# Paired attention units in shared score banks, a three-deep activation store ring, and reordered work in the expert-U phase

A Trainium2 kernel in raw Bass, reviewed for correctness before it was run.

## The reference

~~~python
import math
import jax, jax.numpy as jnp
from jax import lax
import numpy as np
D_MODEL = 1024
BATCH = 1
SEQ = 256
DEPTH = 1
GRID_W = 64
N_DIFF_HEADS = 4
DIFF_HEAD_DIM = 64
DIFF_V_DIM = 2 * DIFF_HEAD_DIM
ROPE_THETA = 500000.0
ROPE_DIM = DIFF_HEAD_DIM // 4
Q_BLOCK = 128
N_NA_HEADS = 8
NA_HEAD_DIM = 64
NA_KR_MAX = 8
NA_KC = 16
A_QK_W = N_DIFF_HEADS * 2 * DIFF_HEAD_DIM
A_V_W = N_DIFF_HEADS * DIFF_V_DIM
B_W = N_NA_HEADS * NA_HEAD_DIM
IN_W = 2 * A_QK_W + A_V_W + 3 * B_W + 2 * D_MODEL
PEER_HEADS = 8
PEER_N_KEYS = 128
PEER_N_EXPERTS = PEER_N_KEYS * PEER_N_KEYS
PEER_QUERY_DIM = 256
PEER_TOPK = 16
PEER_TOKEN_BLOCK = 128
EPS = 1e-6
kernel_name = "hybrid_diffattn_natten_peer_block"
def rmsnorm(x, g):
    xf = x.astype(jnp.float32)
    y = xf * lax.rsqrt(jnp.mean(xf * xf, axis=-1, keepdims=True) + EPS)
    return (y * g.astype(jnp.float32)).astype(x.dtype)
def rope_tables(seq_len):
    inv_freq = ROPE_THETA ** (-jnp.arange(0, ROPE_DIM, 2, dtype=jnp.float32) / ROPE_DIM)
    ang = jnp.arange(seq_len, dtype=jnp.float32)[:, None] * inv_freq[None, :]
    return jnp.cos(ang), jnp.sin(ang)
def apply_partial_rope(x, cos, sin):
    xr, xp = x[..., :ROPE_DIM], x[..., ROPE_DIM:]
    half = ROPE_DIM // 2
    x1, x2 = xr[..., :half], xr[..., half:]
    c, s = cos.astype(x.dtype), sin.astype(x.dtype)
    rot = jnp.concatenate([x1 * c - x2 * s, x2 * c + x1 * s], axis=-1)
    return jnp.concatenate([rot, xp], axis=-1)
def differential_attention(q, k, v, lam, lam_init, subln_g):
    B, S, _ = v.shape
    H, d = N_DIFF_HEADS, DIFF_HEAD_DIM
    q = q.reshape(B, S, H, 2, d).transpose(0, 2, 3, 1, 4)
    k = k.reshape(B, S, H, 2, d).transpose(0, 2, 3, 1, 4)
    v = v.reshape(B, S, H, DIFF_V_DIM).transpose(0, 2, 1, 3)
    cos, sin = rope_tables(S)
    q = apply_partial_rope(q, cos, sin) * (d ** -0.5)
    k = apply_partial_rope(k, cos, sin)
    n_blocks = S // Q_BLOCK
    qb = q.reshape(B, H, 2, n_blocks, Q_BLOCK, d).transpose(3, 0, 1, 2, 4, 5)
    lam_v = lam.astype(v.dtype)
    def block(q_blk):
        s = jnp.einsum('bhmqd,bhmkd->bhmqk', q_blk, k).astype(jnp.float32)
        p = jax.nn.softmax(s, axis=-1).astype(v.dtype)
        a = p[:, :, 0] - lam_v * p[:, :, 1]
        return jnp.einsum('bhqk,bhkv->bhqv', a, v)
    o = lax.map(block, qb)
    o = o.transpose(1, 0, 3, 2, 4).reshape(B, S, H, DIFF_V_DIM)
    o = rmsnorm(o, subln_g) * (1.0 - lam_init)
    return o.reshape(B, S, H * DIFF_V_DIM)
def neighbourhood_attention(q, k, v, rpb):
    B, S, _ = q.shape
    H, d = N_NA_HEADS, NA_HEAD_DIM
    rows = S // GRID_W
    kr = min(NA_KR_MAX, rows)
    def to_grid(t):
        return t.reshape(B, rows, GRID_W, H, d).transpose(0, 3, 1, 2, 4)
    qg = to_grid(q) * (d ** -0.5)
    kg, vg = to_grid(k), to_grid(v)
    cols = jnp.arange(GRID_W)
    col_start = jnp.clip(cols - NA_KC // 2, 0, GRID_W - NA_KC)
    col_idx = col_start[:, None] + jnp.arange(NA_KC)[None, :]
    col_bias_idx = col_idx - cols[:, None] + (NA_KC - 1)
    def row_block(r):
        rs = jnp.clip(r - kr // 2, 0, rows - kr)
        k_rows = lax.dynamic_slice_in_dim(kg, rs, kr, axis=2)
        v_rows = lax.dynamic_slice_in_dim(vg, rs, kr, axis=2)
        k_nb = k_rows[:, :, :, col_idx, :]
        v_nb = v_rows[:, :, :, col_idx, :]
        q_r = lax.dynamic_index_in_dim(qg, r, axis=2, keepdims=False)
        row_bias_idx = rs + jnp.arange(kr) - r + (NA_KR_MAX - 1)
        bias = rpb[:, row_bias_idx[:, None, None], col_bias_idx[None, :, :]]
        bias = bias.transpose(0, 2, 1, 3)
        s = jnp.einsum('bhcd,bhicjd->bhcij', q_r, k_nb) + bias[None]
        s = s.astype(jnp.float32).reshape(B, H, GRID_W, kr * NA_KC)
        p = jax.nn.softmax(s, axis=-1).astype(v.dtype).reshape(B, H, GRID_W, kr, NA_KC)
        return jnp.einsum('bhcij,bhicjd->bhcd', p, v_nb)
    o = lax.map(row_block, jnp.arange(rows))
    return o.transpose(1, 0, 3, 2, 4).reshape(B, S, H * d)
def peer_ffn(x, w_query, sub_keys, expert_u, expert_v):
    B, S, D = x.shape
    TB, PH, K = PEER_TOKEN_BLOCK, PEER_HEADS, PEER_TOPK
    xt = x.reshape(B * S // TB, TB, D)
    def block(xb):
        q = (xb @ w_query).reshape(TB, PH, 2, PEER_QUERY_DIM // 2)
        s = jnp.einsum('thpd,hpkd->thpk', q, sub_keys).astype(jnp.float32)
        v_half, i_half = lax.top_k(s, K)
        cand = v_half[:, :, 0, :, None] + v_half[:, :, 1, None, :]
        cidx = i_half[:, :, 0, :, None] * PEER_N_KEYS + i_half[:, :, 1, None, :]
        top_s, pos = lax.top_k(cand.reshape(TB, PH, K * K), K)
        idx = jnp.take_along_axis(cidx.reshape(TB, PH, K * K), pos, axis=-1)
        g = jax.nn.softmax(top_s, axis=-1).astype(xb.dtype)
        u = expert_u[idx]
        a = jax.nn.gelu(jnp.einsum('td,thkd->thk', xb, u), approximate=False)
        return jnp.einsum('thk,thkd->td', g * a, expert_v[idx])
    return lax.map(block, xt).reshape(B, S, D)
def setup_inputs(seed: int = 0) -> dict:
    key = jax.random.key(seed)
    ks = jax.random.split(key, 20)
    f32 = jnp.float32
    nrm = lambda k, shape, scale: jax.random.normal(k, shape, f32) * scale
    return {
        "x": nrm(ks[0], (BATCH, SEQ, D_MODEL), 1.0),
        "w_in": nrm(ks[1], (DEPTH, D_MODEL, IN_W), D_MODEL ** -0.5),
        "w_proj_a": nrm(ks[2], (DEPTH, A_V_W, D_MODEL), A_V_W ** -0.5),
        "w_proj_b": nrm(ks[3], (DEPTH, B_W, D_MODEL), B_W ** -0.5),
        "w_out": nrm(ks[4], (DEPTH, D_MODEL, D_MODEL), D_MODEL ** -0.5),
        "norm_mix": 1.0 + nrm(ks[5], (DEPTH, D_MODEL), 0.02),
        "norm_ffn": 1.0 + nrm(ks[6], (DEPTH, D_MODEL), 0.02),
        "norm_final": 1.0 + nrm(ks[7], (D_MODEL,), 0.02),
        "lambda_q1": nrm(ks[8], (DEPTH, DIFF_HEAD_DIM), 0.1),
        "lambda_k1": nrm(ks[9], (DEPTH, DIFF_HEAD_DIM), 0.1),
        "lambda_q2": nrm(ks[10], (DEPTH, DIFF_HEAD_DIM), 0.1),
        "lambda_k2": nrm(ks[11], (DEPTH, DIFF_HEAD_DIM), 0.1),
        "diff_subln": 1.0 + nrm(ks[12], (DEPTH, DIFF_V_DIM), 0.02),
        "na_rpb": nrm(ks[13], (DEPTH, N_NA_HEADS, 2 * NA_KR_MAX - 1, 2 * NA_KC - 1), 0.1),
        "peer_w_query": nrm(ks[14], (DEPTH, D_MODEL, PEER_HEADS * PEER_QUERY_DIM), D_MODEL ** -0.5),
        "peer_sub_keys": nrm(ks[15], (DEPTH, PEER_HEADS, 2, PEER_N_KEYS, PEER_QUERY_DIM // 2), (PEER_QUERY_DIM // 2) ** -0.5),
        "peer_u": nrm(ks[16], (DEPTH, PEER_N_EXPERTS, D_MODEL), D_MODEL ** -0.5),
        "peer_v": nrm(ks[17], (DEPTH, PEER_N_EXPERTS, D_MODEL), 0.5),
    }
def reference(x, w_in, w_proj_a, w_proj_b, w_out, norm_mix, norm_ffn, norm_final,
              lambda_q1, lambda_k1, lambda_q2, lambda_k2, diff_subln, na_rpb,
              peer_w_query, peer_sub_keys, peer_u, peer_v):
    split_points = list(np.cumsum([A_QK_W, A_QK_W, A_V_W, B_W, B_W, B_W, D_MODEL])[:])
    h = x
    for l in range(DEPTH):
        lam_init = 0.8 - 0.6 * math.exp(-0.3 * l)
        lam = (jnp.exp(jnp.sum(lambda_q1[l].astype(jnp.float32) * lambda_k1[l].astype(jnp.float32)))
               - jnp.exp(jnp.sum(lambda_q2[l].astype(jnp.float32) * lambda_k2[l].astype(jnp.float32)))
               + lam_init)
        n = rmsnorm(h, norm_mix[l])
        proj = n @ w_in[l]
        qa, ka, va, qb, kb, vb, ga, gb = jnp.split(proj, split_points, axis=-1)
        y_a = differential_attention(qa, ka, va, lam, lam_init, diff_subln[l])
        y_b = neighbourhood_attention(qb, kb, vb, na_rpb[l])
        merged = (jax.nn.sigmoid(ga) * (y_a @ w_proj_a[l])
                  + jax.nn.sigmoid(gb) * (y_b @ w_proj_b[l]))
        h = h + merged @ w_out[l]
        h = h + peer_ffn(rmsnorm(h, norm_ffn[l]), peer_w_query[l], peer_sub_keys[l],
                         peer_u[l], peer_v[l])
    return rmsnorm(h, norm_final)
_drawn_inputs = setup_inputs
def setup_inputs(seed=0):
    import zlib
    import numpy as np
    out = dict(_drawn_inputs(seed))
    spreads = {}
    factors = {'norm_final': 2.866, 'lambda_k1': 4.413, 'lambda_q2': 4.713}
    for name, (base, spread) in spreads.items():
        noise = np.random.default_rng([zlib.crc32(name.encode()), seed]).standard_normal(out[name].shape)
        drawn = base * np.exp(spread * noise) if base else spread * noise
        out[name] = __import__('jax').numpy.asarray(drawn.astype(out[name].dtype))
    for name, factor in factors.items():
        out[name] = (out[name] * factor).astype(out[name].dtype)
    return out
~~~

## The kernel before

This version passed the check below.

Parts that the change does not touch are left out, as marked.

~~~python
from contextlib import ExitStack
import numpy as np
import concourse.bass as bass
from concourse import mybir
F32 = mybir.dt.float32
F32R = mybir.dt.float32r
U32 = mybir.dt.uint32
ALU = mybir.AluOpType
ACT = mybir.ActivationFunctionType
AX_X = mybir.AxisListType.X
P = 128
T = 256
TB = T // P
D = 1024
C = D // P
DH = 64
HA = 4
HB = 8
GRID_W, KC, KR_MAX = 64, 16, 8
ROWS = T // GRID_W
PH, NK, TOPK = 8, 128, 16
HP = PH * 2
EPS = 1e-6
LAM_INIT = 0.8 - 0.6 * float(np.exp(-0.0))
SCALE = DH ** -0.5
SINK = -3.0e38
MASKED = -1.0e30
T_QA, T_KA, T_VA = 0, HA, 2 * HA
T_QB = 3 * HA
T_KB, T_VB = T_QB + 4, T_QB + 8
T_GATE = T_QB + 12
T_PROJ = T_GATE + 16
T_OUT = T_PROJ + C
T_QUERY = T_OUT + C
T_U = T_QUERY + HP
NE_TILES = NK
T_V = T_U + NE_TILES
T_END = T_V + NE_TILES
RAW = 4
RING = 4
STORE_LAG = 5
LEAD = 3
UNROLL = 8
BY_BLOCK = 3
UNITS_A, UNITS_B = 8, 8
SLOT_A, SLOT_B = T_QB, T_GATE + 1
DVE_FRONT = (1, T_QUERY + 3)
ROPE_AT = {5: (0, 0), 6: (0, 1), 9: (1, 0), 10: (1, 1)}
BIAS_PARTS = 8
HALF_ROT = DH // 8
ROTATED = [(d + HALF_ROT) % (2 * HALF_ROT) if d < 2 * HALF_ROT else d for d in range(32)]
WARM = 12
N_COL = 2 * C + 1
WHOLE_LAG = 2
HALF = C // 2
RCOL_AT = 6
Y_AT = {T_GATE + 1: 0, T_GATE + 2: 1}
GTOK = 4
GSUB = 2
G_STEPS = (P - 16) // GTOK
G_FIRST = 41
G_LAST = G_FIRST + (G_STEPS - 1) // 3 * 8 + (G_STEPS - 1) % 3 * 3
ZERO_PARTS = 32
ZERO_COLS = NK * NK // ZERO_PARTS
HOTS = 4
DVE_LO = 16
EXP_AT = (11, 26)
TURN_AT = 39
LO_LEAD = 2
SCAN_LAG = 6
TINY = 1.0e-30
SHORT_X, SHORT_Y = 4, 4
N_CAND = SHORT_X * TOPK + (TOPK - SHORT_X) * SHORT_Y
APART = 16
NU = T - APART
GROUPS = 4
PER_GROUP = APART // GROUPS
DOTS_U = 12
RANKS_U = DOTS_U // GROUPS
DOT_TILES_U = (49, 55, 65, 68, 79, 84, 92, 97, 105, 111, 119, 124)
XROW_AT = 6
U_BUFS, V_BUFS = 4, 4
DOT_TILES = (10, 22, 38, 50)
DOT_GROUPS = (4, 7, 11, 14)
GELU_GROUPS = (2, 16)
SHARE_GROUPS = (3, 17)
ROW_TILES = (2, 9, 16, 23, 33, 39, 45, 51, 57, 63, 69, 75, 81, 87, 93, 99)
ROUND_TILES = (32, 56, 80, 104)
H_GROUP = 15
TAKE_GROUP = 28
PICK_TILE = 120
WIDE = 6
SLOT = P // GROUPS
# ... lines 94 to 101 left out
    k = at // 8 * 3 + at % 8 // 3
    return k if k < G_STEPS else None
CONST = {}
_at = 0
for _name, _n in (("ident", P), ("cos", T), ("sin", T), ("iota16", 16), ("mask", GRID_W), ("part", 1)):
    CONST[_name] = (_at, _at + _n)
    _at += _n
N_CONST = _at
def unit_slot(n):
    return SLOT_A + n if n < UNITS_A else SLOT_B + n - UNITS_A
def units_at(slot, lag):
    return [n for n in range(UNITS_A + UNITS_B) if unit_slot(n) + lag == slot]
def token_pair(t):
    return T_VA <= t < T_QB or T_VB <= t < T_GATE
def bank_of(t):
    return (t // 2) % 2 if token_pair(t) else t % 2
def last_use(t):
    return max((x for x in range(t) if bank_of(x) == bank_of(t)), default=None)
def evac_engine(t):
    dve = lambda x: T_QB <= x < T_VB or T_GATE <= x < T_QUERY
# ... lines 122 to 125 left out
def build(nc, stream, urows, vrows, const, keys, bias, lamv, gfin, h1_dram, x_dram, a_dram, g_dram, out):
    with ExitStack() as top:
        def psum(name, shape):
            return top.enter_context(nc.psum_tensor(name, shape, F32))
        def sem(name):
            return top.enter_context(nc.semaphore(name))
        def sbs(stack, name, shape, dt=F32):
            return stack.enter_context(nc.sbuf_tensor(name, shape, dt))
# ... lines 134 to 190 left out
        G = sbs(top, "G", [P, NU - P, NK])
# ... lines 192 to 216 left out
        fin = sbs(top, "fin", [P, 12])
        iota = sbs(top, "iota", [P, P])[:]
        with ExitStack() as uphase:
            xhi = sbs(uphase, "xhi", [P, C, T], F32R)
            xlo = sbs(uphase, "xlo", [P, C, T], F32R)
            routeT = sbs(uphase, "routeT", [P, 3, P])
            ghiT = sbs(uphase, "ghiT", [P, P], F32R)
            hot1 = sbs(uphase, "hot1", [P, HOTS - 1, GSUB, P], F32R)
            ghot = sbs(uphase, "ghot", [P, HOTS - 1, GSUB, 2, P], F32R)
            ast = [sbs(uphase, f"ast{s}", [P, T]) for s in range(2)]
        with ExitStack() as vphase:
            hT = sbs(vphase, "hT", [P, C, T])
            sq = sbs(vphase, "sq", [P, C, T])
            hg = sbs(vphase, "hg", [P, C, T])
            again = sbs(vphase, "again", [P, 1])
            epsc = sbs(vphase, "epsc", [P, 1])
            gfc = sbs(vphase, "gfc", [P, C])
        result = hT[:].rearrange("p (b x) t -> p b (x t)", b=TB)
        xtok = qpad[0:APART, 4:8, :].rearrange("p a t -> p (a t)")
# ... lines 236 to 338 left out
        xrow_landed = [sem(f"xrow_landed{s}") for s in range(4)]
        urow_landed = [sem(f"urow_landed{s}") for s in range(U_BUFS + V_BUFS)]
        uoff_ready = sem("uoff_ready")
        dots_done = sem("dots_done")
        dots_gelu = sem("dots_gelu")
        g_landed = [sem(f"g_landed{s}") for s in range(4)]
        shares_ready = sem("shares_ready")
        rounds_done = sem("rounds_done")
        ysum_ready = sem("ysum_ready")
        a_stored = [sem(f"a_stored{s}") for s in range(2)]
        a_landed = [sem(f"a_landed{s}") for s in range(4)]
        final_landed = sem("final_landed")
        g_first = [sem(f"g_first{q}") for q in range(RING)]
        w_ready = sem("w_ready")
        ghi_ready = sem("ghi_ready")
        glo_ready = sem("glo_ready")
        acc_done = sem("acc_done")
        h2_ready = sem("h2_ready")
        sq_done = sem("sq_done")
# ... lines 358 to 372 left out
        def _(sp):
# ... lines 374 to 386 left out
            def load(t, s, row):
                sp.wait_ge(lo_ready, t - RAW + 1)
                sp.dma_start(raw[s][:], row).then_inc(raw_landed[s], 16)
            for t in range(RAW, 4 * RAW):
# ... lines 391 to 396 left out
            with sp.Fori(0, ZERO_PARTS // RAW) as g:
                for s in range(RAW):
                    load(g * RAW + (s + 4 * RAW), s, stream[bass.ds(g * RAW + (s + 4 * RAW), 1)])
                    sp.dma_start(g_parts[bass.ds(g * RAW + s, 1)], zeros).then_inc(g_zeroed, 16)
            with sp.Fori(4 + ZERO_PARTS // RAW, T_QUERY // RAW + 1) as g:
                for s in range(RAW):
                    load(g * RAW + s, s, stream[bass.ds(g * RAW + s, 1)])
            sp.wait_ge(tile_done, T_OUT)
            sp.dma_start(keysT[:], keys).then_inc(keys_landed, 16)
            with sp.Fori(T_QUERY // RAW + 1, T_U // RAW) as g:
                for s in range(RAW):
                    load(g * RAW + s, s, stream[bass.ds(g * RAW + s, 1)])
            sp.wait_ge(evac_dve, evac_engine(T_QUERY - 1)[1])
            sp.dma_start(h1_dram, xT).then_inc(h1_stored, 16)
            def store(i, s2):
                sp.wait_ge(evac_act, i + (act_takings(T_U) + 1))
                sp.dma_start(a_dram[i] if isinstance(i, int) else a_dram[bass.ds(i, 1)], ast[s2][:, 0:NU]).then_inc(a_stored[s2], 16)
            def load_xrow(j):
                if j >= 4:
                    sp.wait_ge(dots_done, j - 3)
                sp.dma_start(xrow[j % 4], x_dram[row_token(j):row_token(j) + 1, :].to_broadcast([P, D])).then_inc(xrow_landed[j % 4], 16)
            for t in range(T_U, T_V):
                load(t, t % RAW, stream[t])
                if t >= T_U + STORE_LAG:
                    store(t - T_U - STORE_LAG, (t - T_U - STORE_LAG) % 2)
                if t == T_U + 1:
                    sp.wait_ge(xtok_ready, 1)
                    sp.dma_start(x_dram, xtok).then_inc(xtok_stored, 16)
                j = dot_at(t - T_U + XROW_AT)
                if j is not None:
                    if j == 0:
                        sp.wait_ge(xtok_stored, 16)
                        sp.wait_ge(gbanks_free, 2)
                    load_xrow(j)
            for s in range(RAW):
                load(T_V + s, s, vrows[s:s + 1])
                i = NE_TILES + s - STORE_LAG
                store(i, i % 2)
                if s == 1:
                    for q in range(4):
                        sp.wait_ge(a_stored[q % 2], 16 * (q // 2 + 1))
                        sp.dma_start(aring[q], a_dram[q]).then_inc(a_landed[q], 16)
            def load_v(i, s):
                row = vrows[i] if isinstance(i, int) else vrows[bass.ds(i, 1)]
                sp.wait_ge(lo_ready, i + (T_V - RAW + 1))
                sp.dma_start(raw[s][:], row).then_inc(raw_landed[s], 16)
            def load_a(i, s):
                sp.wait_ge(w_ready, i - 3)
                sp.dma_start(aring[s], a_dram[bass.ds(i, 1)] if not isinstance(i, int) else a_dram[i]).then_inc(a_landed[s], 16)
                sp.dma_start(gring[s], g_tiles[bass.ds(i, 1)] if not isinstance(i, int) else g_tiles[i]).then_inc(g_landed[s], 16)
            for s in range(RAW):
                load_v(RAW + s, s)
                i = NE_TILES + RAW + s - STORE_LAG
                if i < NE_TILES:
                    store(i, i % 2)
                sp.wait_ge(a_stored[s % 2], 16 * ((RAW + s) // 2 + 1))
                load_a(RAW + s, s)
            for s in range(2):
                sp.wait_ge(a_stored[s], 16 * (NE_TILES // 2))
            def groups(first, end):
                with sp.Fori(first, end) as g:
                    for s in range(RAW):
                        load_v(g * RAW + s, s)
                        load_a(g * RAW + s, s)
            first = 2
            for j, end in enumerate(DOT_GROUPS):
                groups(first, end + 1)
                load_xrow(DOTS_U + j)
# ... lines 465 to 482 left out
        def _(pool):
            pool.memset(ones[:], 1.0).then_inc(ones_ready, 1)
            pool.memset(zeros, 0.0).then_inc(zeros_ready, 1)
            def low(t, s):
                pool.wait_ge(hi_ready, t)
                pool.tensor_tensor(wlo[s], raw[s][:], whi[s].bitcast(F32), ALU.subtract).then_inc(lo_ready, 1)
            pool.wait_ge(lo_ready, DVE_FRONT[1])
            for t in range(DVE_FRONT[1], T_U + DVE_LO):
                low(t, t % RING)
            def gather_u(j):
                if j >= U_BUFS:
                    pool.wait_ge(dots_done, j - U_BUFS + 1)
                s = row_token(j)
                pool.indirect_dma_start(urow[j % U_BUFS], None, urows, bass.IndirectOffsetOnAxis(uoff[:, s:s + 1], 0)).then_inc(urow_landed[j % U_BUFS], 16)
            def gather_v(m):
                r = m // GROUPS
                if r:
                    pool.wait_ge(rounds_done, r)
                s = row_token(m)
                pool.indirect_dma_start(urow[U_BUFS + m % V_BUFS], None, picked, bass.IndirectOffsetOnAxis(uoff[:, s:s + 1], 0)).then_inc(urow_landed[U_BUFS + m % V_BUFS], 16)
            pool.wait_ge(g_zeroed, 16 * ZERO_PARTS)
            pool.wait_ge(offsets_ready, 1)
            pool.wait_ge(gates_ready, 1)
            for h in range(PH):
# ... lines 507 to 514 left out
                for k in range(TOPK):
                    n = h * TOPK + k
                    if h == 0:
                        pool.indirect_dma_start(g_dram, bass.IndirectOffsetOnAxis(goff[:, n:n + 1], 0), gval[:, h, k:k + 1], None).then_inc(g_scattered, 16)
                    else:
                        pool.indirect_dma_start(g_dram, bass.IndirectOffsetOnAxis(goff[:, n:n + 1], 0), gval[:, h, k:k + 1], None,
# ... lines 521 to 537 left out
        def _(act):
# ... lines 539 to 543 left out
            def landings(t):
                return t // RAW + 1
            def hi_at(t):
                if t < T_END:
                    hi(t, t % RING, landings(t))
# ... lines 549 to 566 left out
            def raw_copy(k):
                act.wait_ge(tile_done, k + 1)
                act.activation(qkT[:, k, :], pO[k % 2][:, 0:T], ACT.Copy, scale=SCALE if k < HA else 1.0).then_inc(evac_act, 1)
            for half in range(2):
                part = slice(half * HALF, (half + 1) * HALF)
# ... lines 572 to 577 left out
            for k in range(T_PROJ):
# ... lines 579 to 587 left out
                elif token_pair(k) and k % 2:
# ... lines 589 to 592 left out
                    for b in range(TB):
                        last = act.activation(vtok[:, b, v:v + 2, :], pO[bank_of(k)][:, b * 2 * P:(b + 1) * 2 * P].rearrange("p (v n) -> p v n", v=2),
                                              ACT.Copy, scale=rcol[:, b:b + 1])
                    last.then_inc(evac_act, 2)
                if k > T_GATE:
                    tanh_gate(k - 1 - T_GATE)
# ... lines 599 to 603 left out
                    else:
                        act.wait_ge(pv_done, n + 1)
                        act.activation(yhi[:, HA + (n - UNITS_A) % HA, (n - UNITS_A) // HA * P:((n - UNITS_A) // HA + 1) * P], pM[n % 2][:, 0:P], ACT.Copy).then_inc(yb_hi, 1)
                for n in units_at(k, 1):
                    if n >= UNITS_A:
                        act.wait_ge(inverse_ready, n - UNITS_A + 1)
                        for m in range(2):
                            act.activation(prob[:, n % 2, m, :], prob[:, n % 2, m, :], ACT.Copy, scale=rz[:, n, m:m + 1]).then_inc(prob_normed, 1)
                for n in units_at(k, 0):
                    act.wait_ge(max_ready, n + 1)
                    if n >= 2:
                        if n - 2 < UNITS_A:
                            act.wait_ge(dif_ready, n - 1)
                        else:
                            act.wait_ge(probs_turned, n - 1)
                    for m in range(2):
                        src = pS[m][:, 0:T] if n < UNITS_A else prob[:, n % 2, m, :]
                        act.activation(prob[:, n % 2, m, :], src, ACT.Exp, bias=nmx[:, n, m:m + 1],
                                       accum_out=zs[:, n, m:m + 1]).then_inc(exp_done, 1)
                if k == T_GATE - 1:
                    act.wait_ge(ya_meansq, 1)
                    act.activation(ssA[:, 0, :], ssA[:, 0, :], ACT.Sqrt).then_inc(ya_root, 1)
                if k in Y_AT:
                    j = Y_AT[k]
                    act.wait_ge(y_full, j + 1)
                    act.activation(yhi[:, 0:HA, j * P:(j + 1) * P], yf[:], ACT.Copy).then_inc(y_hi, 1)
# ... lines 630 to 650 left out
            for k in range(T_QUERY, T_U):
                j = k - T_QUERY
                hi_at(k + LEAD)
                act.wait_ge(tile_done, k + 1)
                act.activation(qp[:, j, :], pO[k % 2][:, 0:T], ACT.Copy).then_inc(evac_act, 1)
                if j == 0:
                    rms_root(2)
                if j >= 3:
                    take_scores(j - 3)
                if 1 <= j <= C:
                    normed_hi(j - 1)
                if j == C + 3:
                    act.wait_ge(norm_lo, C)
                    act.wait_ge(xtok_turned, 1)
                    act.activation(xtok.rearrange("p (b n) -> p b n", b=2), pTT[0:APART], ACT.Copy).then_inc(xtok_ready, 1)
            act.preload_act_table(ACT.Gelu)
            def gelu(i):
                act.wait_ge(tile_done, T_U + i + 1)
                if i >= 2:
                    act.wait_ge(a_stored[i % 2], 16 * (i // 2))
                act.activation(ast[i % 2][:, 0:NU], pO[i % 2][:, 0:NU], ACT.Gelu).then_inc(evac_act, 1)
            def low_hots(u):
                act.wait_ge(hots_ready, u + 1)
                last = None
                for tok in range(GSUB):
                    at = u * GSUB + tok
                    last = act.activation(ghots[u % HOTS][:, tok, 1, :], ghots[u % HOTS][:, tok, 0, :].bitcast(F32), ACT.Copy,
                                          scale=routeT[:, 2, at:at + 1])
                last.then_inc(low_hots_ready, 1)
            def u_tile(i):
                if i == NE_TILES - 1:
                    w_hi(0, 0)
                    w_hi(1, 1)
                hi_at(T_U + i + LEAD)
                ahead = 0 if i == G_FIRST - 1 else g_step_at(i + 2) or None
                if ahead is not None:
                    low_hots(2 * ahead)
                if i < 3:
                    take_scores(HP - 3 + i)
                gelu(i)
                if i in EXP_AT:
                    b = EXP_AT.index(i)
                    act.wait_ge(pick_max, b + 1)
                    act.activation(route[:, b, 2], route[:, b, 2], ACT.Exp).then_inc(pick_exp, 1)
                    act.preload_act_table(ACT.Gelu)
                k = g_step_at(i)
                if k is not None:
                    if k == 0:
                        act.wait_ge(h1_stored, 16)
# ... lines 700 to 718 left out
            def gelu_dots(part):
                act.wait_ge(dots_done, APART if part else DOTS_U)
                at = slice(DOTS_U, APART) if part else slice(0, DOTS_U)
                act.activation(dots[:, at], dots[:, at], ACT.Gelu).then_inc(dots_gelu, 1)
            groups(1, GELU_GROUPS[0])
            gelu_dots(0)
# ... lines 725 to 727 left out
            act.wait_ge(rounds_done, PER_GROUP)
            act.activation(ysum, pS[0], ACT.Copy).then_inc(ysum_ready, 1)
            groups(TAKE_GROUP, NE_TILES // 4 - 1)
            for i in range(NE_TILES - 4, NE_TILES - 2):
# ... lines 732 to 759 left out
        def _(dve):
# ... lines 761 to 767 left out
            def low_w(t):
                dve.wait_ge(hi_ready, t)
                dve.tensor_tensor(wlo[t % RING], raw[t % RING][:], whi[t % RING].bitcast(F32), ALU.subtract).then_inc(lo_ready, 1)
            def low_front(t):
                if DVE_FRONT[0] <= t < DVE_FRONT[1]:
# ... lines 773 to 779 left out
            def rms(k):
                dve.wait_ge(ssq_done, k)
                dve.tensor_scalar(rstd[:], (pS[1] if k == 1 else pM[0])[:, 0:T], 1.0 / D, EPS, ALU.mult, ALU.add).then_inc(meansq, 1)
                dve.wait_ge(root, k)
                dve.reciprocal(rstd[:], rstd[:]).then_inc(rstd_ready, 1)
# ... lines 785 to 792 left out
            for half in range(2):
# ... lines 794 to 796 left out
                dve.wait_ge(head_hi, half + 1)
                dve.tensor_tensor(wlo[0][:, part], raw[0][:, part], whi[0][:, part].bitcast(F32), ALU.subtract).then_inc(lo_ready if half else head_lo, 1)
            for c in range(C):
                dve.wait_ge(x_landed[c // 2], 16)
# ... lines 801 to 810 left out
            def lambda_sums():
                dve.wait_ge(const_landed, 16 * 3)
                for m in range(2):
                    link(dve.tensor_tensor(mtmp[:, m, 0:DH], rtmp[:, m, 0:DH], rtmp[:, m, DH:2 * DH], ALU.mult))
                dve.tensor_reduce(lam[:, 0:2], mtmp[:, :, 0:DH], AX_X, ALU.add).then_inc(lam_sums, 1)
            def lambda_rest():
                dve.wait_ge(lam_exps, 1)
# ... lines 818 to 843 left out
            def rope(half, part):
# ... lines 845 to 847 left out
                if part == 0:
                    dve.wait_ge(evac_act, (half + 1) * HA)
                    link(dve.stream_shuffle(turned, raws.rearrange("p h t -> p (h t)"), ROTATED))
                if part == half ^ 1:
# ... lines 852 to 856 left out
            for k in range(T_PROJ + 1):
# ... lines 858 to 874 left out
                if T_QB <= k < T_VB or T_GATE <= k < T_PROJ:
                    dve.wait_ge(tile_done, k + 1)
                    taken = qkT[:, k - T_QB + 8, :] if k < T_VB else gates[:, k - T_GATE, :]
                    dve.tensor_tensor(taken, pO[k % 2][:, 0:T], rstd[:], ALU.mult).then_inc(evac_dve, 1)
                for n in units_at(k - 1, 3):
                    if n >= UNITS_A:
                        pair_low(n)
                for n in units_at(k, 1):
                    dve.wait_ge(exp_done, 2 * (n + 1))
                    if n < UNITS_A:
                        link(dve.reciprocal(rz[:, n, :], zs[:, n, :]))
                        if n >= 2:
                            dve.wait_ge(probs_turned, n - 1)
                        link(dve.tensor_scalar(rtmp[:, 0, :], prob[:, n % 2, 1, :], rz[:, n, 1:2], lam[:, 5:6], ALU.mult, ALU.mult))
                        dve.scalar_tensor_tensor(dif[:, n % 2, :], prob[:, n % 2, 0, :], rz[:, n, 0:1], rtmp[:, 0, :],
                                                 ALU.mult, ALU.add).then_inc(dif_ready, 1)
                        dve.wait_ge(dif_ready, n + 1)
                    else:
                        dve.reciprocal(rz[:, n, :], zs[:, n, :]).then_inc(inverse_ready, 1)
                for n in units_at(k, 0):
                    dve.wait_ge(scores_done, n + 1)
                    if n < UNITS_A:
                        dve.tensor_reduce(nmx[:, n, :], pSS[:, :, 0:T], AX_X, ALU.max, negate=True).then_inc(max_ready, 1)
                    else:
                        h, b = (n - UNITS_A) % HA, (n - UNITS_A) // HA
                        if n == UNITS_A:
                            dve.wait_ge(bias_masked, TB * ROWS)
                        if n - 2 >= UNITS_A:
                            dve.wait_ge(probs_turned, n - 1)
                        dve.scalar_tensor_tensor(prob[:, n % 2, :, :], pSS[:, :, 0:T], SCALE,
                                                 biasm[:, b, 2 * h:2 * h + 2, :], ALU.mult, ALU.add).then_inc(scores_taken, 1)
                        dve.wait_ge(scores_taken, n - UNITS_A + 1)
                        dve.tensor_reduce(nmx[:, n, :], prob[:, n % 2, :, :], AX_X, ALU.max, negate=True).then_inc(max_ready, 1)
                for n in units_at(k, 2):
                    take_turned(n)
                if T_QB <= k < T_PROJ and k not in Y_AT:
                    low_front(k + LEAD)
                if T_VB <= k < T_GATE:
                    dve.wait_ge(bias_landed, 16 * BIAS_PARTS)
# ... lines 914 to 925 left out
            for k in range(T_PROJ, T_OUT):
# ... lines 927 to 929 left out
                link(dve.scalar_tensor_tensor(mtmp[:, 0, :], gates[:, j, :], 1.0, pO[k % 2][:, 0:T], ALU.add, ALU.mult))
                dve.scalar_tensor_tensor(mtmp[:, 1, :], gates[:, C + j, :], 1.0, pO[k % 2][:, T:2 * T], ALU.add, ALU.mult).then_inc(evac_dve, 1)
                dve.wait_ge(evac_dve, evac_engine(k)[1])
                dve.tensor_tensor(mfull[:, j % 2, :], mtmp[:, 0, :], mtmp[:, 1, :], ALU.add).then_inc(m_full, 1)
# ... lines 934 to 948 left out
            for k in range(T_OUT, T_QUERY):
                j = k - T_OUT
                dve.wait_ge(tile_done, k + 1)
                dve.scalar_tensor_tensor(xT[:, j, :], pO[k % 2][:, 0:T], 0.5, xT[:, j, :], ALU.mult, ALU.add).then_inc(evac_dve, 1)
                dve.wait_ge(evac_dve, evac_engine(k)[1])
                low_front(k + LEAD)
                gained_low(C, j)
                if j >= 2:
                    add_square(j - 1)
            at_lo = [T_U + DVE_LO]
            def more_low(n):
                for _ in range(n):
                    low_w(at_lo[0])
                    at_lo[0] += 1
            def top16_both(vals, idx, src, work, lows=0):
                first = [mark(dve.max(vals[b][:, 0:8], src[b])) for b in range(TB)]
                left = []
                for b in range(TB):
                    dve.wait_ge(dve_order, first[b])
                    dve.max_index(idx[b][:, 0:8], vals[b][:, 0:8], src[b])
                    left.append(mark(dve.match_replace(work[b], vals[b][:, 0:8], src[b], SINK)))
                second = []
                if lows:
# ... lines 972 to 980 left out
            def best_keys(pairs, lows=0):
                dve.wait_ge(sbank_taken, max(hp for hp, _ in pairs) + 1)
                return top16_both([top_v[:, b, hp, :] for hp, b in pairs], [top_i[:, b, hp, :] for hp, b in pairs],
                                  [sc[:, b, hp, :] for hp, b in pairs], [scm[:, x, :] for x in range(len(pairs))], lows)
# ... lines 985 to 1009 left out
            shifted = pTT[:, 1, 2 * PH * TOPK:4 * PH * TOPK].bitcast(U32).rearrange("p (s h k) -> p s h k", s=2, h=PH)
            e4 = eq[:].rearrange("p (h k) x -> p h k x", h=PH)
            dve.wait_ge(xtok_ready, 1)
            dve.tensor_copy(ident2, ident)
            for q in range(2):
                dve.tensor_copy(chosen[q].rearrange("p (j q) -> p j q", j=GROUPS), ident.rearrange("p (j n) -> p j n", j=GROUPS)[:, :, q * SLOT // 2:q * SLOT // 2 + PER_GROUP])
            dve.tensor_copy(steps16, K("iota16"))
            for b in range(TB):
                if b:
                    dve.wait_ge(lo_ready, T_U + DVE_LO)
                    for hp in range(HP - SCAN_LAG, HP, 2):
                        found = best_keys([(hp, 1), (hp + 1, 1)], 1)
                        more_low(1)
                    dve.wait_ge(dve_order, found)
                dve.tensor_copy(keys_of[:, b].rearrange("p h q k -> p (h q k)"), top_i[:, b].rearrange("p h k -> p (h k)"))
                link(dve.tensor_copy(first_of[:, b].rearrange("p h q k -> p (h q k)"), top_v[:, b].rearrange("p h k -> p (h k)")))
                first, second = first_of[:, b, :, 0, :], pairs[:, b, :, 1, :]
                dve.tensor_tensor(cand[:, b, :, 0:split].rearrange("p h (x y) -> p h x y", y=TOPK),
                                  first[:, :, 0:SHORT_X].unsqueeze(3).to_broadcast([P, PH, SHORT_X, TOPK]),
# ... lines 1029 to 1129 left out
            def v_low(i, s):
                dve.wait_ge(hi_ready, i + T_V)
                dve.tensor_tensor(wlo[s], raw[s][:], whi[s].bitcast(F32), ALU.subtract).then_inc(lo_ready, 1)
            def next_parts(i, s, turn):
                dve.wait_ge(glo_ready, i + 1)
# ... lines 1135 to 1196 left out
            for b in range(3):
                dve.wait_ge(acc_done, b + 1)
                two = slice(2 * b, 2 * b + 2)
                link(dve.tensor_tensor(hT[:, two, :], wide_pairs[b][:, :, NU:NU + T], hT[:, two, :], ALU.add))
                dve.tensor_tensor(hT[:, two, 0:NU], wide_pairs[b][:, :, 0:NU], hT[:, two, 0:NU], ALU.add).then_inc(h2_ready, 1)
                if b == 1:
                    dve.wait_ge(sq_done, 1)
                    fold(0, 1).then_inc(sq_paired, 1)
            dve.wait_ge(acc_done, 4)
            dve.tensor_tensor(hT[:, 6:8, :], pS[1].rearrange("p (h t) -> p h t", h=2), hT[:, 6:8, :], ALU.add).then_inc(h2_ready, 1)
            dve.wait_ge(h2_ready, 4)
            dve.wait_ge(acc_done, 5)
            dve.tensor_tensor(hT[:, 7, 0:NU], end7, hT[:, 7, 0:NU], ALU.add).then_inc(h2_ready, 1)
            dve.wait_ge(sq_done, 3)
            link(fold(4, 5))
# ... lines 1212 to 1224 left out
        def _(pe):
# ... lines 1226 to 1231 left out
            def tile_wait(t):
                pe.wait_ge(lo_ready, t + 1)
                if last_use(t) is not None:
                    by_dve, count = evac_engine(last_use(t))
                    pe.wait_ge(evac_dve if by_dve else evac_act, count)
            def tile(s, bank, mh, ml):
                return split_product(pO[bank][:, 0:T], [(whi[s][:, c, :], wlo[s][:, c, :], mh[:, c, :], ml[:, c, :]) for c in range(C)])
            def tile_arriving(t, mh, ml, high, low):
                if last_use(t) is not None:
                    by_dve, count = evac_engine(last_use(t))
                    pe.wait_ge(evac_dve if by_dve else evac_act, count)
                s, dst = t % RING, pO[bank_of(t)][:, 0:T]
                last = None
                for c in range(C + WHOLE_LAG):
                    if c == 0:
                        pe.wait_ge(lo_ready, t + 1)
                    if c < C:
                        pe.wait_ge(high[0], high[1] + c + 1)
# ... lines 1250 to 1256 left out
            def token_tiles(s, bank, b):
                tok = slice(b * P, (b + 1) * P)
                return split_product(pO[bank][:, b * 2 * P:(b + 1) * 2 * P],
                                     [(xhi[:, c, tok], xlo[:, c, tok], whis[:, s:s + 2, c, :], wlos[:, s:s + 2, c, :]) for c in range(C)])
            def square_sum(bank, k):
                pe.wait_ge(squares_added, k)
                ins = pe.matmul(bank[:, 0:T], ones[:], gates[:, 0, :], start=True, stop=k == 1)
                if k == 2:
                    pe.wait_ge(squares, C + 1)
                    ins = pe.matmul(bank[:, 0:T], ones[:], gates[:, C - 1, :], start=False, stop=True)
                ins.then_inc(ssq_done, 1)
            def scores(n):
                if 1 <= n <= UNITS_A:
                    pe.wait_ge(exp_done, 2 * n)
                elif n > UNITS_A:
                    pe.wait_ge(scores_taken, n - UNITS_A)
                last = None
                u = n if n < UNITS_A else n - UNITS_A
                h, b = u % HA, u // HA
                q0, k0 = (0, HA) if n < UNITS_A else (8, 12)
                if n == 0:
                    pe.wait_ge(roped, 2)
                if n == UNITS_A:
                    pe.wait_ge(evac_dve, evac_engine(T_VB - 1)[1])
                    pe.wait_ge(evac_act, evac_engine(T_GATE - 1)[1])
                for m in range(2):
                    rows = slice(m * DH, (m + 1) * DH)
                    last = pe.matmul(pS[m][:, 0:T], qkT[rows, q0 + h, b * P:(b + 1) * P], qkT[rows, k0 + h, :],
                                     start=True, stop=True)
                last.then_inc(scores_done, 1)
            def turn(n):
                if n >= 2:
                    pe.wait_ge(turned_taken, n - 1)
                last = None
                if n < UNITS_A:
                    pe.wait_ge(dif_ready, n + 1)
                    for kb in range(TB):
# ... lines 1294 to 1302 left out
            def times_v(n):
# ... lines 1304 to 1309 left out
                if n == 0:
                    pe.wait_ge(evac_act, evac_engine(T_QB - 1)[1])
                if n < UNITS_A:
                    for kb in range(TB):
# ... lines 1314 to 1330 left out
            def two_tiles():
# ... lines 1332 to 1346 left out
                pe.wait_ge(head_hi, 2)
                pe.wait_ge(lo_ready, 1)
                for c in range(HALF, C):
                    pe.wait_ge(gain_hi, c + 1)
# ... lines 1351 to 1365 left out
                for c in range(C):
                    rest(1, c)
                pe.wait_ge(lo_ready, 2)
                for c in range(C):
                    last = low(1, c, c == C - 1)
# ... lines 1371 to 1374 left out
            for k in range(T_PROJ):
# ... lines 1376 to 1378 left out
                elif token_pair(k):
                    if k % 2 == 0:
                        tile_wait(k)
                        pe.wait_ge(lo_ready, k + 2)
                        token_tiles(k % RING, bank_of(k), 0)
                    else:
# ... lines 1385 to 1420 left out
            def score_keys(hp):
                if hp == 0:
                    pe.wait_ge(keys_landed, 16)
                if hp >= 2:
                    pe.wait_ge(sbank_taken, hp - 1)
                pe.wait_ge(evac_act, evac_engine(T_QUERY + hp)[1])
                last = None
                for b in range(TB):
# ... lines 1429 to 1466 left out
            for i in range(NE_TILES):
# ... lines 1468 to 1471 left out
                s = (T_U + i) % RING
                tile_wait(T_U + i)
                if k is None:
                    split_product(pO[i % 2][:, 0:NU], [(whi[s][:, c, :], wlo[s][:, c, :], xhi[:, c, 0:NU], xlo[:, c, 0:NU]) for c in range(C)]).then_inc(tile_done, 1)
                else:
                    for half in range(2):
# ... lines 1478 to 1498 left out
            def v_wait(i):
                pe.wait_ge(lo_ready, i + (T_V + 1))
                pe.wait_ge(glo_ready, i + 1)
            def v_tile(i, s):
# ... lines 1503 to 1520 left out
            for c in range(C):
                if c in (4, 5):
                    pe.wait_ge(evac_act, act_takings(T_U) + NE_TILES - 1 + c % 4)
                last = v_products(0, 0, c, opening=True)
            last.then_inc(tile_done, 1)
# ... lines 1526 to 1604 left out
def kernel(x, w_in, w_proj_a, w_proj_b, w_out, norm_mix, norm_ffn, norm_final,
# ... lines 1606 to 1629 left out
    for name, a in (("stream", stream), ("vrows", vrows), ("xcol", xcol), ("consts", constants()), ("count", count),
# ... lines 1631 to 1633 left out
        aps[name] = nc.dram_tensor(f"in_{name}", a.shape, mybir.dt.from_np(a.dtype), kind="ExternalInput").ap()
    h1_dram = nc.dram_tensor("h1_scratch", (P, C, T), F32).ap()
    x_dram = nc.dram_tensor("x_scratch", (APART, D), F32).ap()
    a_dram = nc.dram_tensor("a_scratch", (NE_TILES, P, NU), F32).ap()
    g_dram = nc.dram_tensor("g_scratch", (NK * NK * P, 1), F32).ap()
    out = nc.dram_tensor("out_0", (P, TB, D), F32, kind="ExternalOutput").ap()
# ... lines 1640 to 1645 left out
~~~

## The change

The change handles attention units two at a time. Both units of a pair go to one slot, and their scores fill the two column halves of the score banks, so the PE waits once per pair. GELU results of the U tiles pass through three store buffers of exactly `NU` columns. From tile 48 on, ACT takes a tile's GELU before it splits the next weight tile. One more low-part subtraction moves to Pool, and DVE waits for Pool only just before its own first subtraction.

~~~diff
--- before.py
+++ after.py
@@ -38,8 +38,10 @@
 T_END = T_V + NE_TILES
 RAW = 4
 RING = 4
 STORE_LAG = 5
+AST = 3
+GELU_FIRST = 48
 LEAD = 3
 UNROLL = 8
 BY_BLOCK = 3
 UNITS_A, UNITS_B = 8, 8
@@ -62,9 +64,9 @@
 G_LAST = G_FIRST + (G_STEPS - 1) // 3 * 8 + (G_STEPS - 1) % 3 * 3
 ZERO_PARTS = 32
 ZERO_COLS = NK * NK // ZERO_PARTS
 HOTS = 4
-DVE_LO = 16
+DVE_LO = 17
 EXP_AT = (11, 26)
 TURN_AT = 39
 LO_LEAD = 2
 SCAN_LAG = 6
@@ -107,9 +109,11 @@
     CONST[_name] = (_at, _at + _n)
     _at += _n
 N_CONST = _at
 def unit_slot(n):
-    return SLOT_A + n if n < UNITS_A else SLOT_B + n - UNITS_A
+    return SLOT_A + (n | 1) if n < UNITS_A else SLOT_B + (n - UNITS_A | 1)
+def unit_columns(n):
+    return slice(n % 2 * T, (n % 2 + 1) * T)
 def units_at(slot, lag):
     return [n for n in range(UNITS_A + UNITS_B) if unit_slot(n) + lag == slot]
 def token_pair(t):
     return T_VA <= t < T_QB or T_VB <= t < T_GATE
@@ -222,9 +226,9 @@
             routeT = sbs(uphase, "routeT", [P, 3, P])
             ghiT = sbs(uphase, "ghiT", [P, P], F32R)
             hot1 = sbs(uphase, "hot1", [P, HOTS - 1, GSUB, P], F32R)
             ghot = sbs(uphase, "ghot", [P, HOTS - 1, GSUB, 2, P], F32R)
-            ast = [sbs(uphase, f"ast{s}", [P, T]) for s in range(2)]
+            ast = [sbs(uphase, f"ast{s}", [P, NU]) for s in range(AST)]
         with ExitStack() as vphase:
             hT = sbs(vphase, "hT", [P, C, T])
             sq = sbs(vphase, "sq", [P, C, T])
             hg = sbs(vphase, "hg", [P, C, T])
@@ -344,9 +348,9 @@
         g_landed = [sem(f"g_landed{s}") for s in range(4)]
         shares_ready = sem("shares_ready")
         rounds_done = sem("rounds_done")
         ysum_ready = sem("ysum_ready")
-        a_stored = [sem(f"a_stored{s}") for s in range(2)]
+        a_stored = [sem(f"a_stored{s}") for s in range(AST)]
         a_landed = [sem(f"a_landed{s}") for s in range(4)]
         final_landed = sem("final_landed")
         g_first = [sem(f"g_first{q}") for q in range(RING)]
         w_ready = sem("w_ready")
@@ -409,17 +413,19 @@
             sp.wait_ge(evac_dve, evac_engine(T_QUERY - 1)[1])
             sp.dma_start(h1_dram, xT).then_inc(h1_stored, 16)
             def store(i, s2):
                 sp.wait_ge(evac_act, i + (act_takings(T_U) + 1))
-                sp.dma_start(a_dram[i] if isinstance(i, int) else a_dram[bass.ds(i, 1)], ast[s2][:, 0:NU]).then_inc(a_stored[s2], 16)
+                sp.dma_start(a_dram[i] if isinstance(i, int) else a_dram[bass.ds(i, 1)], ast[s2][:]).then_inc(a_stored[s2], 16)
+            def stored(i):
+                sp.wait_ge(a_stored[i % AST], 16 * (i // AST + 1))
             def load_xrow(j):
                 if j >= 4:
                     sp.wait_ge(dots_done, j - 3)
                 sp.dma_start(xrow[j % 4], x_dram[row_token(j):row_token(j) + 1, :].to_broadcast([P, D])).then_inc(xrow_landed[j % 4], 16)
             for t in range(T_U, T_V):
                 load(t, t % RAW, stream[t])
                 if t >= T_U + STORE_LAG:
-                    store(t - T_U - STORE_LAG, (t - T_U - STORE_LAG) % 2)
+                    store(t - T_U - STORE_LAG, (t - T_U - STORE_LAG) % AST)
                 if t == T_U + 1:
                     sp.wait_ge(xtok_ready, 1)
                     sp.dma_start(x_dram, xtok).then_inc(xtok_stored, 16)
                 j = dot_at(t - T_U + XROW_AT)
@@ -430,12 +436,12 @@
                     load_xrow(j)
             for s in range(RAW):
                 load(T_V + s, s, vrows[s:s + 1])
                 i = NE_TILES + s - STORE_LAG
-                store(i, i % 2)
+                store(i, i % AST)
                 if s == 1:
                     for q in range(4):
-                        sp.wait_ge(a_stored[q % 2], 16 * (q // 2 + 1))
+                        stored(q)
                         sp.dma_start(aring[q], a_dram[q]).then_inc(a_landed[q], 16)
             def load_v(i, s):
                 row = vrows[i] if isinstance(i, int) else vrows[bass.ds(i, 1)]
                 sp.wait_ge(lo_ready, i + (T_V - RAW + 1))
@@ -447,13 +453,13 @@
             for s in range(RAW):
                 load_v(RAW + s, s)
                 i = NE_TILES + RAW + s - STORE_LAG
                 if i < NE_TILES:
-                    store(i, i % 2)
-                sp.wait_ge(a_stored[s % 2], 16 * ((RAW + s) // 2 + 1))
+                    store(i, i % AST)
+                stored(RAW + s)
                 load_a(RAW + s, s)
-            for s in range(2):
-                sp.wait_ge(a_stored[s], 16 * (NE_TILES // 2))
+            for i in range(NE_TILES - AST, NE_TILES):
+                stored(i)
             def groups(first, end):
                 with sp.Fori(first, end) as g:
                     for s in range(RAW):
                         load_v(g * RAW + s, s)
@@ -609,16 +615,16 @@
                         act.wait_ge(inverse_ready, n - UNITS_A + 1)
                         for m in range(2):
                             act.activation(prob[:, n % 2, m, :], prob[:, n % 2, m, :], ACT.Copy, scale=rz[:, n, m:m + 1]).then_inc(prob_normed, 1)
                 for n in units_at(k, 0):
-                    act.wait_ge(max_ready, n + 1)
+                    act.wait_ge(max_ready, (n | 1) + 1 if n < UNITS_A else n + 1)
                     if n >= 2:
                         if n - 2 < UNITS_A:
                             act.wait_ge(dif_ready, n - 1)
                         else:
                             act.wait_ge(probs_turned, n - 1)
                     for m in range(2):
-                        src = pS[m][:, 0:T] if n < UNITS_A else prob[:, n % 2, m, :]
+                        src = pS[m][:, unit_columns(n)] if n < UNITS_A else prob[:, n % 2, m, :]
                         act.activation(prob[:, n % 2, m, :], src, ACT.Exp, bias=nmx[:, n, m:m + 1],
                                        accum_out=zs[:, n, m:m + 1]).then_inc(exp_done, 1)
                 if k == T_GATE - 1:
                     act.wait_ge(ya_meansq, 1)
@@ -665,11 +671,11 @@
                     act.activation(xtok.rearrange("p (b n) -> p b n", b=2), pTT[0:APART], ACT.Copy).then_inc(xtok_ready, 1)
             act.preload_act_table(ACT.Gelu)
             def gelu(i):
                 act.wait_ge(tile_done, T_U + i + 1)
-                if i >= 2:
-                    act.wait_ge(a_stored[i % 2], 16 * (i // 2))
-                act.activation(ast[i % 2][:, 0:NU], pO[i % 2][:, 0:NU], ACT.Gelu).then_inc(evac_act, 1)
+                if i >= AST:
+                    act.wait_ge(a_stored[i % AST], 16 * (i // AST))
+                act.activation(ast[i % AST][:], pO[i % 2][:, 0:NU], ACT.Gelu).then_inc(evac_act, 1)
             def low_hots(u):
                 act.wait_ge(hots_ready, u + 1)
                 last = None
                 for tok in range(GSUB):
@@ -680,15 +686,19 @@
             def u_tile(i):
                 if i == NE_TILES - 1:
                     w_hi(0, 0)
                     w_hi(1, 1)
-                hi_at(T_U + i + LEAD)
                 ahead = 0 if i == G_FIRST - 1 else g_step_at(i + 2) or None
                 if ahead is not None:
                     low_hots(2 * ahead)
                 if i < 3:
                     take_scores(HP - 3 + i)
-                gelu(i)
+                if i < GELU_FIRST:
+                    hi_at(T_U + i + LEAD)
+                    gelu(i)
+                else:
+                    gelu(i)
+                    hi_at(T_U + i + LEAD)
                 if i in EXP_AT:
                     b = EXP_AT.index(i)
                     act.wait_ge(pick_max, b + 1)
                     act.activation(route[:, b, 2], route[:, b, 2], ACT.Exp).then_inc(pick_exp, 1)
@@ -891,18 +901,18 @@
                         dve.wait_ge(dif_ready, n + 1)
                     else:
                         dve.reciprocal(rz[:, n, :], zs[:, n, :]).then_inc(inverse_ready, 1)
                 for n in units_at(k, 0):
-                    dve.wait_ge(scores_done, n + 1)
+                    dve.wait_ge(scores_done, (n | 1) + 1)
                     if n < UNITS_A:
-                        dve.tensor_reduce(nmx[:, n, :], pSS[:, :, 0:T], AX_X, ALU.max, negate=True).then_inc(max_ready, 1)
+                        dve.tensor_reduce(nmx[:, n, :], pSS[:, :, unit_columns(n)], AX_X, ALU.max, negate=True).then_inc(max_ready, 1)
                     else:
                         h, b = (n - UNITS_A) % HA, (n - UNITS_A) // HA
                         if n == UNITS_A:
                             dve.wait_ge(bias_masked, TB * ROWS)
                         if n - 2 >= UNITS_A:
                             dve.wait_ge(probs_turned, n - 1)
-                        dve.scalar_tensor_tensor(prob[:, n % 2, :, :], pSS[:, :, 0:T], SCALE,
+                        dve.scalar_tensor_tensor(prob[:, n % 2, :, :], pSS[:, :, unit_columns(n)], SCALE,
                                                  biasm[:, b, 2 * h:2 * h + 2, :], ALU.mult, ALU.add).then_inc(scores_taken, 1)
                         dve.wait_ge(scores_taken, n - UNITS_A + 1)
                         dve.tensor_reduce(nmx[:, n, :], prob[:, n % 2, :, :], AX_X, ALU.max, negate=True).then_inc(max_ready, 1)
                 for n in units_at(k, 2):
@@ -957,8 +967,10 @@
                     add_square(j - 1)
             at_lo = [T_U + DVE_LO]
             def more_low(n):
                 for _ in range(n):
+                    if at_lo[0] == T_U + DVE_LO:
+                        dve.wait_ge(lo_ready, T_U + DVE_LO)
                     low_w(at_lo[0])
                     at_lo[0] += 1
             def top16_both(vals, idx, src, work, lows=0):
                 first = [mark(dve.max(vals[b][:, 0:8], src[b])) for b in range(TB)]
@@ -1015,9 +1027,8 @@
                 dve.tensor_copy(chosen[q].rearrange("p (j q) -> p j q", j=GROUPS), ident.rearrange("p (j n) -> p j n", j=GROUPS)[:, :, q * SLOT // 2:q * SLOT // 2 + PER_GROUP])
             dve.tensor_copy(steps16, K("iota16"))
             for b in range(TB):
                 if b:
-                    dve.wait_ge(lo_ready, T_U + DVE_LO)
                     for hp in range(HP - SCAN_LAG, HP, 2):
                         found = best_keys([(hp, 1), (hp + 1, 1)], 1)
                         more_low(1)
                     dve.wait_ge(dve_order, found)
@@ -1265,11 +1276,11 @@
                     pe.wait_ge(squares, C + 1)
                     ins = pe.matmul(bank[:, 0:T], ones[:], gates[:, C - 1, :], start=False, stop=True)
                 ins.then_inc(ssq_done, 1)
             def scores(n):
-                if 1 <= n <= UNITS_A:
+                if n % 2 == 0 and 2 <= n <= UNITS_A:
                     pe.wait_ge(exp_done, 2 * n)
-                elif n > UNITS_A:
+                elif n % 2 == 0 and n > UNITS_A:
                     pe.wait_ge(scores_taken, n - UNITS_A)
                 last = None
                 u = n if n < UNITS_A else n - UNITS_A
                 h, b = u % HA, u // HA
@@ -1280,9 +1291,9 @@
                     pe.wait_ge(evac_dve, evac_engine(T_VB - 1)[1])
                     pe.wait_ge(evac_act, evac_engine(T_GATE - 1)[1])
                 for m in range(2):
                     rows = slice(m * DH, (m + 1) * DH)
-                    last = pe.matmul(pS[m][:, 0:T], qkT[rows, q0 + h, b * P:(b + 1) * P], qkT[rows, k0 + h, :],
+                    last = pe.matmul(pS[m][:, unit_columns(n)], qkT[rows, q0 + h, b * P:(b + 1) * P], qkT[rows, k0 + h, :],
                                      start=True, stop=True)
                 last.then_inc(scores_done, 1)
             def turn(n):
                 if n >= 2:
~~~

## The check

The check is the build for the chip, then a run in the instruction-level simulator with its race detector on. The run must end, and the outputs must be finite and agree with the reference within bounds. The ways it can end:

A. it passes
B. a data race: two accesses to the same memory (SBUF, PSUM or DRAM) that nothing orders, a PSUM bank conflict among them
C. a semaphore race: a wait that different increments can meet, or an increment or clear that is not ordered with a wait and can change what the wait sees
D. deadlock or hang: instructions wait on each other for ever, whether the build finds the cycle, the simulator stops, or the run times out
E. NaN or inf turns up in an output or on the way
F. wrong values: finite, but they differ from the reference by more than the check allows
G. a read of memory that was never written or still holds another tile's data, or an access out of bounds
H. the build refuses the kernel: no space, an operand or instruction that the hardware rules do not allow, or a check of the builder such as low-precision accumulation
I. the chip stops the program with an error

## The review, before the run

**Score banks `pS` (PE writes; DVE and ACT read).**
- `pS[1]` is elsewhere viewed as `(h t)` with h=2, so a bank holds 512 columns. `unit_columns(n)` gives 0:256 or 256:512, which fits.
- The PE refills the banks only at even n. For n=2..8 it waits `exp_done >= 2*n`, which covers both exps of all units up to n-1. For n=10, 12, 14 it waits `scores_taken >= n - 8`, which covers both earlier B units.
- The odd unit needs no wait, because it writes the other half and follows in PE order.
- DVE waits `scores_done >= (n | 1) + 1`, so no read meets the odd matmul in the same bank.
- ACT waits `max_ready >= (n | 1) + 1` for A units. Its exp therefore cannot overlap DVE's reduce of the other half, which would be a bank conflict. B units are read from `pS` by DVE alone.
- `start=True` of the odd unit clears written-bits, not data (the Trainium skill, "PSUM — Partial Sum Buffer"). The even group is a single finished matmul. `token_tiles` already packs two groups into one bank.

**Slots.**
- A units sit at 13, 15, 17, 19 and B units at 26, 28, 30, 32. Odd units keep their old slots, and units of equal parity stay two slots apart.
- `prob`, `dif` and `pM` are indexed by `n % 2`, and their waits name unit n-2. Examples are `dif_ready, n - 1` and `probs_turned, n - 1`. These relations survive pairing.
- The single `rtmp` is protected by `dve.wait_ge(dif_ready, n + 1)` before the second unit of the pair reuses it.
- `nmx`, `zs` and `rz` have one entry per unit.
- A single-buffered tensor between later stages in the omitted lines could deadlock under pairing. Nothing visible points to one.

**Store ring.**
- Store i-3 must land before `gelu(i)`, through `a_stored[i % AST] >= 16 * (i // AST)`. Store i itself waits on gelu i, so each semaphore has one DMA in flight.
- SP issues store i-3 at t = T_U+i+2, behind a load that needs `lo_ready >= T_U+i-1`. That closes no cycle.
- The residue counts are 43, 43 and 42. The final `stored(125..127)` waits for 16·42, 16·43 and 16·43, which match.
- `stored(4..7)` waits for 32, 32, 48 and 48, which is right.
- Three buffers of 960 bytes replace two of 1024, so the U phase grows by 832 bytes per partition. The visible V-phase tensors end below `ast`. Total free space is not visible.

**Order in `u_tile`.**
- `gelu(i)` needs tile i, whose high part was made in `u_tile(i-3)`, so GELU first cannot starve the PE. `hi` reuses the slot of tile i-1, which is already done by then.
- `take_scores` and `low_hots` now precede `hi_at(T_U + i + LEAD)` for every i, including i<48.
- `take_scores` is safe: the PE cannot pass tile i+2 without gelu i, so it never needs that high part first.
- `low_hots(2 * ahead)` waits on DVE. It would hang if DVE performed `low_w(T_U+i+3)` before those hots. With `LO_LEAD = 2`, DVE should want only tile i+2 at that point.

**`DVE_LO = 17`.**
- Pool ends at tile T_U+16, leaving `lo_ready` at T_U+17. `more_low` waits for exactly that before DVE's first increment, so the two producers stay ordered.
- The early part of `best_keys` has its own `sbank_taken` and `dve_order` waits and does not need the old barrier.
- Every later `more_low` now concerns one tile further on. ACT stops in `u_tile(26)` for `pick_max` after `hi(T_U+29)`. DVE may therefore have gone no further than tile T_U+29 by then, a margin that shrinks by one.

**Least trusted place.** It is DVE's interleaving of `more_low` with routing and hot construction, against ACT's `low_hots` and `pick_max` waits. Both the later `hi_at` and the shifted `DVE_LO` spend slack there, and those DVE lines are omitted. A fault would be a hang. The explicit `LO_LEAD` and the running counter `at_lo` suggest that the slack holds.

**Numerics.** The products, functions and operands are unchanged. Only placement and order move.

Chances: A 70%, B 6%, C 2%, D 12%, E 1%, F 2%, G 2%, H 4%, I 1%.

Forecast: A.

## The result

The version failed with a data race.

~~~text
RaceCondition: Single-core race (core 0)
WRITE(wlos) without proper synchronization with prior op WRITE(wlos) which is DVE instruction #617, but this WRITE is only synchronized with DVE instructions through #616.
Prior Instruction I-5144 : DVE TensorTensor wait:S[hi_ready]>=115 out=[dt.float32r@wlos_set+3072:[[4096, 128], [1, 1024]]] in=[dt.float32@raw3_set:[[1024, 128], [1, 1024]], dt.float32@whis_set+3072:[[4096, 128], [1, 1024]]] op=AluOpType.subtract  update:S[lo_ready]++1
Current Instruction I-5149 : DVE TensorTensor wait:S[hi_ready]>=115 out=[dt.float32r@wlos_set+3072:[[4096, 128], [1, 1024]]] in=[dt.float32@raw3_set:[[1024, 128], [1, 1024]], dt.float32@whis_set+3072:[[4096, 128], [1, 1024]]] op=AluOpType.subtract  update:S[lo_ready]++1
~~~

## The repair

A later version passed the same check. Against the failing version:

~~~diff
--- before.py
+++ after.py
@@ -1023,19 +1023,19 @@
             e4 = eq[:].rearrange("p (h k) x -> p h k x", h=PH)
             dve.wait_ge(xtok_ready, 1)
             dve.tensor_copy(ident2, ident)
             for q in range(2):
                 dve.tensor_copy(chosen[q].rearrange("p (j q) -> p j q", j=GROUPS), ident.rearrange("p (j n) -> p j n", j=GROUPS)[:, :, q * SLOT // 2:q * SLOT // 2 + PER_GROUP])
             dve.tensor_copy(steps16, K("iota16"))
             for b in range(TB):
                 if b:
                     for hp in range(HP - SCAN_LAG, HP, 2):
-                        found = best_keys([(hp, 1), (hp + 1, 1)], 1)
+                        found = best_keys([(hp, 1), (hp + 1, 1)], int(hp > HP - SCAN_LAG))
                         more_low(1)
                     dve.wait_ge(dve_order, found)
                 dve.tensor_copy(keys_of[:, b].rearrange("p h q k -> p (h q k)"), top_i[:, b].rearrange("p h k -> p (h k)"))
                 link(dve.tensor_copy(first_of[:, b].rearrange("p h q k -> p (h q k)"), top_v[:, b].rearrange("p h k -> p (h k)")))
                 first, second = first_of[:, b, :, 0, :], pairs[:, b, :, 1, :]
                 dve.tensor_tensor(cand[:, b, :, 0:split].rearrange("p h (x y) -> p h x y", y=TOPK),
                                   first[:, :, 0:SHORT_X].unsqueeze(3).to_broadcast([P, PH, SHORT_X, TOPK]),
                                   second.unsqueeze(2).to_broadcast([P, PH, SHORT_X, TOPK]), ALU.add)
                 found = mark(dve.tensor_tensor(cand[:, b, :, split:N_CAND].rearrange("p h (x y) -> p h x y", y=SHORT_Y),
~~~

## Why

**The fault.** One tile's low part is subtracted twice on DVE. The change raises `DVE_LO` from 16 to 17, which moves the start of a running counter, but it leaves the number of DVE subtractions drawn from that counter as it was.

**The numbers.** `T_QUERY` is 56 and `HP` is 16, so `T_U` is 72. Pool runs `for t in range(DVE_FRONT[1], T_U + DVE_LO)`. Its last tile was 87 and is now 88. The DVE counter `at_lo = [T_U + DVE_LO]` started at 88 and now starts at 89. No hunk of the change takes away a `more_low` or a `lows` argument. With the same number of calls, the counter therefore ends one tile later than before.

**The message.** Both instructions wait for `hi_ready` >= 115 and write `wlos_set+3072`. That is what `low_w(115)` emits, since `dve.wait_ge(hi_ready, t)` carries the tile number and 115 % 4 is slot 3. The printed `more_low` cannot yield 115 twice, because `at_lo[0] += 1` follows every call there. `low_front` stops below tile 59, and `v_low` waits for at least `T_V`. The other `low_w(115)` must therefore come from code that names its tile without the counter.

Tile 115 is 72 + 43, and `G_FIRST + LO_LEAD` is also 43. This fits a later loop that takes tile `i + LO_LEAD` from tile 41 of the U phase onwards. In the passing version the counter would then have ended with 114, exactly before it.

**Why it is a race.** Two successive writers of one `wlos` slot are normally four tiles apart, and the later one waits for a higher `hi_ready`. Here both wait for 115. The second wait is already met when the first instruction may start, and nothing else makes the second wait for the first. The tool says this: the second write is "only synchronized with DVE instructions through #616", and the first is #617.

**The miscount behind it.** Each `low_w` also increments `lo_ready`. After the second one, `lo_ready` is 117 while only 116 tiles (0 to 115) are done. From then on, a wait on `lo_ready` for 117 or more can be met one tile early. `load(119, ...)` waits for 116, which the first subtraction of tile 115 supplies. SP may then refill `raw[3]` while the second subtraction still reads it. `tile_wait(116)` waits for 117, which the duplicate supplies. The checker reported the two writes, and no run shown displays these consequences.

**The repair.** It changes one argument: `int(hp > HP - SCAN_LAG)` in place of `1`. The loop runs hp = 10, 12, 14, so only the first trip passes 0 and draws one subtraction fewer. The counter ends one tile earlier and the second `low_w(115)` is gone. This cures the fault, because it removes the extra instruction and its extra increment. It does not add a wait between the two writes.

The paired score banks, the store ring, the order of `gelu` and `hi_at`, and the moved `lo_ready` wait are all untouched by the repair. They are not the cause.

**Not settled.** The line that emits the other `low_w(115)` and the body under `if lows:` are left out. It is therefore inferred that the other call sits at the start of a loop over `i + LO_LEAD`, and that the counter supplies the earlier of the two instructions.

## On a chip

By the code, yes: the extra `lo_ready` increment lets PE start a tile, and SP refill a `raw` slot, one tile too early, so wrong values could result depending on timing. The two writes by themselves would store the same data if `raw[3]` and `whi[3]` were unchanged, but `load(119, ...)` is already free to overwrite `raw[3]`. No run on a chip is shown.

## The review in hindsight

The review looked at the right constant and stopped halfway. It wrote "Every later `more_low` now concerns one tile further on." It then used that only to measure slack against ACT's `low_hots` and `pick_max` waits. It did not follow the counter to its end.

It checked the seam where Pool hands over to DVE, and that check was right: Pool leaves `lo_ready` at 89 and `more_low` waits for 89. It did not check the other seam. Yet it had itself noted a second way of naming tiles: "With `LO_LEAD = 2`, DVE should want only tile i+2 at that point." A counter and an index that both name tiles must together name each tile exactly once.

The closing step, "The explicit `LO_LEAD` and the running counter `at_lo` suggest that the slack holds", treated the counter as reassurance. The diff showed the opposite risk. `DVE_LO` goes up by one, Pool takes one tile more, and no DVE subtraction is taken away. Since the earlier version passed, the total should have been suspected of being one too high, unless a line left out ends its work by reading `at_lo`.

The least trusted place was the right area, but it was expected to fail as a hang, and B was given 6%.

## What to carry to other kernels

When a change moves the border between two producers, count the whole range: every item must be made exactly once, so one more on one side means one fewer on the other. If part of the work is named by a running counter and the rest by a loop index, work out the counter's last value and compare it with the index's first. A duplicate can first show as an unordered write on a single engine, because both copies wait for the same semaphore value. Remove the duplicate rather than order it, since an extra increment that it makes would still shift the later waits on that semaphore.
